# A change to a kernel

A Trainium2 kernel in raw Bass. Each change is traced through the code before it is run; then its result is given, and at the end why.

## The inputs

From the reference program:

~~~python
D_MODEL = 1024
BATCH = 1
SEQ = 128
DEPTH = 2
DEC_BATCH = 1
DEC_SEQ = 128
PAST_LEN = 128
GRID_W = 64
N_EVEN = (DEPTH + 1) // 2
N_ODD = DEPTH // 2
EPS = 1e-6
SSD_HEADS = 16
SSD_HEAD_DIM = 64
D_SSD = SSD_HEADS * SSD_HEAD_DIM
SSD_GROUPS = 2
SSD_STATE = 128
SSD_CONV = 5
SSD_CHUNK = 128
CONV_DIM = D_SSD + 2 * SSD_GROUPS * SSD_STATE
ATT_HEADS = 16
ATT_KV_HEADS = 4
ATT_REP = ATT_HEADS // ATT_KV_HEADS
ATT_HEAD_DIM = 64
D_ATT = ATT_HEADS * ATT_HEAD_DIM
ATT_KV_DIM = ATT_KV_HEADS * ATT_HEAD_DIM
WINDOW = 128
ATT_BLOCK = 128
ATT_SCALE = ATT_HEAD_DIM ** -0.5
ROPE_BASE = 10000.0
GLA_HEADS = 4
GLA_DK = D_MODEL // 2
GLA_DV = D_MODEL
GLA_HEAD_K = GLA_DK // GLA_HEADS
GLA_HEAD_V = GLA_DV // GLA_HEADS
GLA_LOWRANK = 16
GLA_GATE_NORM = 16.0
GLA_CHUNK = 64
N_EXPERT_GROUPS = 4
EXPERTS_PER_GROUP = 4
N_EXPERTS = N_EXPERT_GROUPS * EXPERTS_PER_GROUP
TOP_K = 2
D_EXPERT = 512
D_IN_EVEN = D_SSD + CONV_DIM + 2 * SSD_HEADS + D_ATT + 2 * ATT_KV_DIM
~~~

The reference program's inputs, by name, type and shape:

~~~text
x_prompt: float32 [1, 128, 1024]
x_sample: float32 [1, 128, 1024]
cache_k_attn: float32 [1, 1, 128, 4, 64]
cache_v_attn: float32 [1, 1, 128, 4, 64]
state_ssd_fwd: float32 [1, 1, 16, 64, 128]
state_ssd_bwd: float32 [1, 1, 16, 64, 128]
state_gla_fwd: float32 [1, 1, 4, 128, 256]
state_gla_bwd: float32 [1, 1, 4, 128, 256]
c: float32 [1, 1024]
c_ctx: float32 [1024]
w_ada: float32 [2, 1024, 6144]
b_ada: float32 [2, 6144]
norm_mix_w: float32 [2, 1024]
norm_ffn_w: float32 [2, 1024]
w_in_even: float32 [1, 1024, 4128]
conv_w: float32 [1, 5, 1536]
conv_b: float32 [1, 1536]
dt_bias_fwd: float32 [1, 16]
dt_bias_bwd: float32 [1, 16]
a_log_fwd: float32 [1, 16]
a_log_bwd: float32 [1, 16]
d_skip: float32 [1, 16]
ssd_norm_w: float32 [1, 1024]
attn_sink: float32 [1, 16]
w_out_even: float32 [1, 2048, 1024]
w_in_odd: float32 [1, 1024, 3104]
w_gk2_fwd: float32 [1, 16, 512]
b_gk_fwd: float32 [1, 512]
w_gk2_bwd: float32 [1, 16, 512]
b_gk_bwd: float32 [1, 512]
gla_norm_w: float32 [1, 256]
w_out_odd: float32 [1, 1024, 1024]
w_router_group: float32 [2, 1024, 4]
b_router_group: float32 [2, 4]
w_router_expert: float32 [2, 1024, 16]
b_router_expert: float32 [2, 16]
w_gate_exp: float32 [2, 16, 1024, 512]
w_up_exp: float32 [2, 16, 1024, 512]
w_down_exp: float32 [2, 16, 512, 1024]
final_norm_w: float32 [1024]
~~~

## The kernel

This version passes the check below. Parts that the changes do not touch are left out, as marked.

~~~python
from contextlib import ExitStack
import numpy as np
import concourse.bass as bass
from concourse import mybir
F32 = mybir.dt.float32
ACT = mybir.ActivationFunctionType
ALU = mybir.AluOpType
AX = mybir.AxisListType
P = 128
D = 1024
KT = D // P
T = 256
NS = 2
GRID_W = 64
EPS = 1e-6
HEADS, HP, NST = 16, 64, 128
CONV_TILES = 12
TAPS = 5
KVH = 4
SCALE = 0.125
LOWRANK = 16
GH, GK, GV, CH = 4, 128, 256, 64
GLA_SCALE = float(GK) ** -0.5
NE, FE = 16, 512
FT = FE // P
CHUNK = 2048
RING = 6
PER_EXPERT = 6
PAIRS = NE // 2
CAP = 64
PAIR_ORDER = [(a, c) for a in range(2) for c in range(4)] + [(a, c) for a in range(2) for c in (4, 5)]
assert 2 * PER_EXPERT % RING == 0 and RING >= PER_EXPERT
COMBOS = ((0, 0, 0), (0, 0, 1), (0, 1, 1), (0, 1, 0), (1, 0, 0), (1, 1, 1))
BADA, NMIX, NFFN = 0, 96, 112
CONVW, CONVB, SSDN, GLAN, FINN, CVEC, CCTX = 128, 188, 200, 208, 210, 218, 226
(IDENT, ONES, MEAN_D, MEAN_V, LE, GE, GT, LT, BLE, BGE, BGT, BLT, COS, SIN, ROT, IOTA) = range(16)
NCONST = 17
ADA = 384
FAR = 1024.0
# ... lines 40 to 64 left out
DTX, DTA, DTT, DTE, DTU, DTL, DT, TE, WS = 0, 64, 128, 192, 256, 320, 384, 448, 480
CBM = 512
MX, NEGM, RSUM, SNKD, SNKE, RINV = 0, 16, 32, 48, 64, 80
(LG, GMAX, OHG, GEX, EPR, EL, EMX, OH1, P2, M2, OH2, DEN, GPR, LOC, CMB, VAL, VMX, SEL, RK, CNT) = \
    (0, 40, 48, 56, 64, 96, 104, 120, 128, 136, 144, 152, 156, 160, 192, 224, 232, 256, 288, 320)
def build(nc, A, O):
    with ExitStack() as ctx:
        def sb(name, shape):
            return ctx.enter_context(nc.sbuf_tensor(name, shape, F32))
        sems = {}
        def S(name):
            if name not in sems:
                sems[name] = ctx.enter_context(nc.semaphore(name))
            return sems[name]
        ring = sb("ring", [P, RING, CHUNK])
        cst = sb("cst", [P, NCONST, P])
# ... lines 81 to 85 left out
        mods = sb("mods", [P, 2, 48, NS])
# ... lines 87 to 109 left out
        need = ctx.enter_context(nc.sbuf_tensor("need", [P, 2], mybir.dt.int32))
        pref = sb("pref", [P, 4])
        eps = sb("eps", [P, 1])
        ps = ctx.enter_context(nc.psum_tensor("ps", [P, 8, 512], F32))
        zero = rows[:, :, :].rearrange("p a b -> p (a b)")
        def C(n):
            return cst[:, n, :]
        def W(i):
            return wide[:, i, :]
# ... lines 119 to 122 left out
        U = xpf[:, 0:2048]
        KTC, KTL, KTP = xpf[:, 0:512], xpf[:, 512:1024], xpf[:, 1024:1536]
        QR, KR = xpf[:, 1536:2560], xpf[:, 2560:3072]
        ATT = xpf[:, 0:1024].rearrange("p (s h t) -> p s h t", s=NS, h=GH)
        ATB = xpf[:, 1024:2048].rearrange("p (s h t) -> p s h t", s=NS, h=GH)
        CT = W(0).rearrange("p (i t) -> p i t", i=PAIRS)
        DISP, DISW = W(2), W(3)
        HG = W(1)[:, 0:1024].rearrange("p (k c) -> p k c", k=KT)
        YS = W(1)[:, 1024:2048]
        HACT = W(4)[:, 0:512].rearrange("p (a f c) -> p a f c", a=2, f=FT)
        SIL = W(4)[:, 512:1024].rearrange("p (a f c) -> p a f c", a=2, f=FT)
        YT = W(5)[:, 0:1024].rearrange("p (m a c) -> p m a c", m=KT, a=2)
        O_HG = W(4)[:, 1024:1536].rearrange("p (k c) -> p k c", k=KT)
        O_ACT, O_SIL = (W(4)[:, c:c + 256].rearrange("p (f c) -> p f c", f=FT) for c in (1536, 1792))
        O_YT = W(5)[:, 1024:1536].rearrange("p (m c) -> p m c", m=KT)
        O_CT = W(5)[0:CAP, 1536:1792]
        O_DISP, O_DISW = W(5)[:, 1792:1920], W(5)[:, 1920:2048]
        O_YS = W(1)[0:CAP, 0:1024]
        def tk(s):
            return slice(s * P, (s + 1) * P)
        def heads(ap, n=HEADS):
            return ap.rearrange("p (h w) -> p h w", h=n)
        w_in = (A["w_in_even"][0], A["w_in_odd"][0])
        w_out = (A["w_out_even"][0], A["w_out_odd"][0])
        IN = ([1024 + 256 * i for i in range(6)] + [3616, 3872] + [2592 + 256 * i for i in range(4)]
              + [256 * i for i in range(4)],
              [256 * i for i in range(12)])
        n_ada = 6 * D // 256
        n_first = 2 * D // 256
        n_out = (w_out[0].shape[0] // 256, w_out[1].shape[0] // 256)
        per_pair = n_ada // PAIRS
        a_slots = ((W(0), W(1), W(3)), tuple(x[:, :, :].rearrange("p k t -> p (k t)") for x in (zs, yatt, qT)))
        a_sums = (W(4).rearrange("p (c g n) -> p c g n", c=4, g=NS), xbf[:, 0:3 * 512].rearrange("p (c g n) -> p c g n", c=3, g=NS))
        def dve_tiles(n):
            return 5 if n < n_first else 6 if n < n_ada else KT
        def summed(n, rounds=0):
            return rounds * (per_pair * KT * NS) + NS * sum(dve_tiles(x) for x in range(n + 1))
        pos, at = {}, 0
        for name, n in (("in0", len(IN[0])), ("out0", n_out[0]), ("moe0", NE * PER_EXPERT), ("in1", len(IN[1])), ("out1", n_out[1]), ("moe1", NE * PER_EXPERT)):
            pos[name] = at
            at += n
        def slot(n, k):
            return ring[:, n % RING, :].rearrange("p (k n) -> p k n", k=k)
        def wait_landed(pe, n, rounds=0):
            pe.wait_ge(S(f"landed{n % RING}"), rounds * 16 + 16 * (n // RING + 1))
        def stepper(eng, name):
            count = [0]
            def step(ins):
                count[0] += 1
                ins.then_inc(S(name), 1)
                eng.wait_ge(S(name), count[0])
            return step
        def place(i, n):
            return (i % 2) * (n // 2) + i // 2
        def mm(pe, out, lhsT, rhs, first, last, shared=False):
            return pe.matmul(out, lhsT, rhs, start=first, stop=last, skip_group_check=shared)
        block = ctx.enter_context(nc.Block())
        @block.sync
        def _(sp):
            def load(n, src, k, rounds=0):
                sp.dma_start(slot(n, k), src).then_inc(S(f"landed{n % RING}"), 16)
            def wait_free(n, rounds=0):
                sp.wait_ge(S("slot_used"), rounds * RING + (n + 1 - RING))
            def ada(l, c):
                if l == 0:
                    n, rounds = c, 0
                else:
                    n, (rounds, c) = n_ada + c[1], (c[0], c[0] * per_pair + c[1])
                if l or n >= 3:
                    sp.wait_ge(S("mac_summed"), rounds * per_pair + (n - 2))
                src = A["w_ada"][l].rearrange("(k p) n -> p k n", p=P)[:, :, bass.ds(c * 256, 256)]
                sp.dma_start(a_slots[l][n % 3].rearrange("p (k n) -> p k n", k=KT), src).then_inc(S(f"ada_landed{n % 3}"), 16)
            def w_in_load(l, j):
                n = pos[f"in{l}"] + j
                if n >= RING:
                    wait_free(n)
                load(n, w_in[l][:, IN[l][j]:IN[l][j] + 256].rearrange("(k p) n -> p k n", p=P), KT)
# ... lines 200 to 205 left out
            for l in range(2):
# ... lines 207 to 214 left out
                wd = A["w_down_exp"][l].rearrange("e (j k p) d -> p e j k d", p=P, k=2)
                def expert(e, c, n):
                    if c < 4:
                        src = wgu[c // 2][:, bass.ds(e, 1), :, (c % 2) * 256:(c % 2 + 1) * 256]
                        return slot(n, KT), src.rearrange("p a k f -> p (a k) f")
                    src = wd[:, bass.ds(e, 1), c - 4, :, :]
                    return slot(n, 2), src.rearrange("p a k d -> p (a k) d")
                if l == 0:
                    sp.wait_ge(S("slot_used"), pos["out0"] + n_out[0])
                with sp.Fori(0, PAIRS) as i:
                    for n, (a, c) in enumerate(PAIR_ORDER):
                        if l == 0 and n in (2, 4, 6):
                            ada(1, (i, n // 2 - 1))
                        wait_free(base + n, i * (2 * PER_EXPERT // RING))
                        dst, src = expert(i * 2 + a, c, base + n)
                        sp.dma_start(dst, src).then_inc(S(f"landed{(base + n) % RING}"), 16)
                sp.wait_ge(S("need"), l + 1)
                most = sp.value_load(need[0:1, l:l + 1], min_val=0, max_val=T)
                with sp.If(most > CAP):
                    sp.wait_ge(S("slot_used"), base + NE * PER_EXPERT)
                    with sp.Fori(0, NE) as e:
                        with sp.Fori(1, T // CAP) as r:
                            it = e * (T // CAP - 1) + r
                            for c in range(PER_EXPERT):
                                sp.wait_ge(S(f"o{l}_used"), it * PER_EXPERT + (c + 1 - PER_EXPERT))
                                dst, src = expert(e, c, c)
                                sp.dma_start(dst, src).then_inc(S(f"o{l}_landed{c}"), 16)
                    sp.wait_ge(S(f"o{l}_used"), (NE * (T // CAP - 1) + 1) * PER_EXPERT)
            for s in range(NS):
                sp.wait_ge(S("y_tok"), 2 * s + 2)
                sp.dma_start(O[s][0], xtok[:, s, :]).then_inc(S("y_stored"), 16)
            sp.wait_ge(S("y_stored"), 32)
        O_STEPS = 6
        SMALL = 16 * (7 + 8 + 2 + 1 + 4)
        @block.gpsimd
        def _(pool):
            def load(dst, src):
                pool.dma_start(dst, src).then_inc(S("small_in"), 16)
            def spread(src, n):
                return src.rearrange("(a n) -> a n", a=1).broadcast_to([P, n])
# ... lines 255 to 291 left out
        def _(pe):
            def used(ins):
                ins.then_inc(S("slot_used"), 1)
            def turn(out, in_, n=P):
                return pe.transpose(out, in_, cst[0:n, IDENT, 0:n])
# ... lines 297 to 305 left out
            def ada(bank, col, sums, n, rounds=0):
                direct = range(dve_tiles(n), KT)
                if direct:
                    w = a_slots[0][n % 3].rearrange("p (k n) -> p k n", k=KT)
                    pe.wait_ge(S(f"ada_landed{n % 3}"), 16 * (n // 3 + 1))
                for m in range(2):
                    for k in direct:
                        mm(pe, ps[:, bank, col + 2 * m:col + 2 * m + 2], w[:, k, m * P:(m + 1) * P], csilu[:, k, :], k == direct[0], False, shared=True)
                    if m == 0:
                        pe.wait_ge(S("mac"), summed(n, rounds))
                    for g in range(NS):
                        last = mm(pe, ps[:, bank, col + 2 * m + g:col + 2 * m + g + 1], sums[:, g, m * P:(m + 1) * P], cst[:, ONES, 0:1], not direct, True, shared=True)
                last.then_inc(S("mac_summed"), 1)
            def ada0(n):
                ada(0, ADA + 4 * n, a_sums[0][:, n % 4], n)
            def norm(i):
                pe.wait_ge(S("sq"), i + 1)
                if i == 0:
                    pe.wait_ge(S("mods"), 1)
                for k in range(KT):
                    last = mm(pe, ps[:, 0, 0:T], C(MEAN_D), hT[:, k, :], k == 0, k == KT - 1)
                last.then_inc(S("ss"), 1)
            def project(n, b, by_token):
                wait_landed(pe, n)
                for m in range(2):
                    for k in range(KT):
                        if by_token:
                            last = mm(pe, ps[:, b, m * T:(m + 1) * T], hT[:, k, tk(m)], slot(n, KT)[:, k, :], k == 0, k == KT - 1)
                        else:
                            last = mm(pe, ps[:, b, m * T:(m + 1) * T], slot(n, KT)[:, k, m * P:(m + 1) * P], hT[:, k, :], k == 0, k == KT - 1)
                used(last)
# ... lines 337 to 349 left out
            def out_project(l, src):
                for c in range(n_out[l]):
                    n = pos[f"out{l}"] + c
                    wait_landed(pe, n)
                    for k in range(2):
                        t = 2 * c + k
                        for m in range(KT):
                            last = mm(pe, ps[:, 4 + m // 2, (m % 2) * T:(m % 2 + 1) * T], slot(n, 2)[:, k, m * P:(m + 1) * P],
                                      src(t), t == 0 and m % 2 == 0, t == 2 * n_out[l] - 1, shared=True)
                    used(last)
# ... lines 360 to 551 left out
            def moe(l):
# ... lines 553 to 578 left out
                    last.then_inc(S("ct_raw"), 1)
                pe.wait_ge(S("ct"), 4 * l + 4)
                base = pos[f"moe{l}"]
                def gate_up(bank, x, n0, wait, mark, cap=CAP):
                    for c in range(4):
                        wait(n0 + c)
                        for m in range(2):
                            o = (c // 2) * FT * cap + (2 * (c % 2) + m) * cap
                            for k in range(KT):
                                last = mm(pe, ps[:, bank, o:o + cap], slot(n0 + c, KT)[:, k, m * P:(m + 1) * P], x[:, k, :], k == 0, k == KT - 1)
                        mark(last)
                def down(bank, x, n0, wait, mark, cap=CAP):
                    wait(n0)
                    wait(n0 + 1)
                    for m in range(KT):
                        for f in range(FT):
                            last = mm(pe, ps[:, bank, m * cap:(m + 1) * cap], slot(n0 + f // 2, 2)[:, f % 2, m * P:(m + 1) * P], x[:, f, :], f == 0, f == FT - 1)
                            if m == KT - 1 and f % 2:
                                mark(last)
                def gather(i):
                    for k in range(KT):
                        for s in range(NS):
                            last = mm(pe, ps[:, k // 4, (k % 4) * P:(k % 4 + 1) * P], xtok[:, s, k * P:(k + 1) * P],
                                      DISP[:, bass.ds(i * P + s * D, P)], s == 0, s == 1)
                    last.then_inc(S("gathered"), 1)
                def turn_out():
                    for k in range(KT):
                        last = turn(ps[:, k // 4, (k % 4) * P:(k % 4 + 1) * P], YT[:, k].rearrange("p a c -> p (a c)"))
                    last.then_inc(S("ys_raw"), 1)
                def scatter(i):
                    for m in range(KT):
                        last = mm(pe, ps[:, 4 + m // 2, (m % 2) * T:(m % 2 + 1) * T], YS[:, m * P:(m + 1) * P],
                                  CT[:, bass.ds(i, 1), :], False, False, shared=True)
                    last.then_inc(S("scattered"), 1)
                def pair(i, first=False, final=False):
                    def wait(n):
                        wait_landed(pe, n, i * (2 * PER_EXPERT // RING))
                    done = i + (l * PAIRS)
                    pe.wait_ge(S("hg"), done * 2 + 2)
                    if not first:
                        pe.wait_ge(S("yt0"), done)
                    gate_up(2, HG[:, :, 0:CAP], base, wait, used)
                    if not first:
                        pe.wait_ge(S("yt1"), done)
                        turn_out()
                    gate_up(3, HG[:, :, CAP:2 * CAP], base + 4, wait, used)
                    pe.wait_ge(S("hact"), done * 2 + 1)
                    if l == 0:
                        for c in range(per_pair):
                            ada(2, 4 * c, a_sums[1][:, c], n_ada + c, i)
                    if not first:
                        pe.wait_ge(S("ys"), done * 2)
                        scatter(i - 1)
                    if not final:
                        gather(i + 1)
                    if l == 0:
                        pe.wait_ge(S("mods"), i + 3)
                    down(2, HACT[:, 0], base + 8, wait, used)
                    pe.wait_ge(S("hact"), done * 2 + 2)
                    down(3, HACT[:, 1], base + 10, wait, used)
                gather(0)
                pair(0, first=True)
                with pe.Fori(1, PAIRS - 1) as i:
                    pair(i)
                pair(PAIRS - 1, final=True)
                pe.wait_ge(S("yt0"), (l + 1) * PAIRS)
                pe.wait_ge(S("yt1"), (l + 1) * PAIRS)
                turn_out()
                pe.wait_ge(S("ys"), (l + 1) * PAIRS * 2)
                scatter(PAIRS - 1)
                pe.wait_ge(S("need"), l + 1)
                most = pe.value_load(need[0:1, l:l + 1], min_val=0, max_val=T)
                with pe.If(most > CAP):
                    pe.sem_inc(S(f"o{l}_used"), PER_EXPERT)
                    with pe.Fori(0, NE) as e:
                        with pe.Fori(1, T // CAP) as r:
                            it = e * (T // CAP - 1) + r
                            def wait(n):
                                pe.wait_ge(S(f"o{l}_landed{n % RING}"), it * 16)
                            def mark(ins):
                                ins.then_inc(S(f"o{l}_used"), 1)
                            pe.wait_ge(S(f"o{l}_v"), it * O_STEPS + (1 - O_STEPS))
                            for k in range(KT):
                                for s in range(NS):
                                    last = mm(pe, ps[:, 0, k * CAP:(k + 1) * CAP], xtok[:, s, k * P:(k + 1) * P],
                                              O_DISP[:, s * CAP:(s + 1) * CAP], s == 0, s == 1)
                            last.then_inc(S(f"o{l}_p"), 1)
                            for s in range(NS):
                                last = mm(pe, ps[0:CAP, 1, tk(s)], O_DISW[:, s * CAP:(s + 1) * CAP], C(IDENT), True, True)
                            last.then_inc(S(f"o{l}_p"), 1)
                            pe.wait_ge(S(f"o{l}_v"), it * O_STEPS + (3 - O_STEPS))
                            gate_up(2, O_HG, 0, wait, mark)
                            pe.wait_ge(S(f"o{l}_v"), it * O_STEPS + (4 - O_STEPS))
                            down(3, O_ACT, 4, wait, mark)
                            pe.wait_ge(S(f"o{l}_v"), it * O_STEPS + (5 - O_STEPS))
                            for k in range(KT):
                                last = mm(pe, ps[0:CAP, k // 4, (k % 4) * P:(k % 4 + 1) * P], O_YT[:, k, :], C(IDENT), True, True)
                            last.then_inc(S(f"o{l}_p"), 1)
                            pe.wait_ge(S(f"o{l}_v"), it * O_STEPS)
                            for m in range(KT):
                                last = mm(pe, ps[:, 4 + m // 2, (m % 2) * T:(m % 2 + 1) * T], O_YS[:, m * P:(m + 1) * P],
                                          O_CT, False, False, shared=True)
                            last.then_inc(S(f"o{l}_p"), 1)
            pe.wait_ge(S("csilu"), 2)
            for n in range(n_first):
# ... lines 684 to 699 left out
        def _(act):
            def load(dst, src, name):
                act.dma_start(dst, src).then_inc(S(name), 16)
# ... lines 703 to 722 left out
            def norm(i):
                act.wait_ge(S("x_ready"), i + 1)
                if i == 3:
                    act.wait_ge(S("gla_stored"), 32)
                act.activation(hT[:, :, :], xT[:, :, :], ACT.Square).then_inc(S("sq"), 1)
                act.wait_ge(S("eps"), 1)
                act.wait_ge(S("ss"), i + 1)
                act.activation(rstd[:, 0, :], ps[:, 0, 0:T], ACT.Sqrt, bias=eps[:, :]).then_inc(S("rms"), 1)
# ... lines 731 to 847 left out
            def moe(l):
# ... lines 849 to 852 left out
                for g in range(4):
                    act.wait_ge(S("htok_raw"), 4 * l + g + 1)
                    act.activation(xtok[:, g // 2, (g % 2) * 512:(g % 2 + 1) * 512], ps[:, g, :], ACT.Copy).then_inc(S("htok"), 1)
                for q in range(4):
                    act.wait_ge(S("ct_raw"), 4 * l + q + 1)
                    act.activation(W(0)[:, q * 512:(q + 1) * 512], ps[:, q, :], ACT.Copy).then_inc(S("ct"), 1)
                base = pos[f"moe{l}"]
                def hg(n):
                    act.wait_ge(S("gathered"), n)
                    act.activation(W(1)[:, 0:512], ps[:, 0, :], ACT.Copy).then_inc(S("hg"), 1)
                def ys(n):
                    act.wait_ge(S("ys_raw"), n)
                    act.activation(YS[:, 0:512], ps[:, 0, :], ACT.Copy).then_inc(S("ys"), 1)
                def silu(i, a):
                    act.wait_ge(S("slot_used"), i * (2 * PER_EXPERT) + (base + 4 * a + 4))
                    act.activation(SIL[:, a], ps[:, 2 + a, 0:256].rearrange("p (f c) -> p f c", f=FT), ACT.Silu).then_inc(S("sil"), 1)
                def pair(i, first=False, final=False):
                    done = i + (l * PAIRS)
                    silu(i, 0)
                    if not first:
                        ys(done)
                    silu(i, 1)
                    if not final:
                        hg(done + 2)
                    act.wait_ge(S("slot_used"), i * (2 * PER_EXPERT) + (base + 10))
                    act.activation(YT[:, :, 0, :], ps[:, 2, :].rearrange("p (m c) -> p m c", m=KT), ACT.Copy).then_inc(S("yt0"), 1)
                hg(l * PAIRS + 1)
                pair(0, first=True)
                with act.Fori(1, PAIRS - 1) as i:
                    pair(i)
                pair(PAIRS - 1, final=True)
                ys((l + 1) * PAIRS)
                act.wait_ge(S("need"), l + 1)
                most = act.value_load(need[0:1, l:l + 1], min_val=0, max_val=T)
                with act.If(most > CAP):
                    with act.Fori(1, NE * (T // CAP - 1) + 1) as it:
                        act.wait_ge(S(f"o{l}_used"), it * PER_EXPERT + 4)
                        act.activation(O_SIL, ps[:, 2, 0:256].rearrange("p (f c) -> p f c", f=FT), ACT.Silu).then_inc(S(f"o{l}_a"), 1)
            norm(0)
            even()
            norm(1)
# ... lines 894 to 899 left out
            for g in range(4):
                act.wait_ge(S("y_turned"), g + 1)
                act.activation(xtok[:, g // 2, (g % 2) * 512:(g % 2 + 1) * 512], ps[:, 1 + g, :], ACT.Copy).then_inc(S("y_tok"), 1)
            act.wait_ge(S("cache_stored"), 32)
        @block.vector
        def _(dve):
            step = stepper(dve, "dve_step")
            tt, ts, stt = dve.tensor_tensor, dve.tensor_scalar, dve.scalar_tensor_tensor
            def t2(c, n, s=NS):
                return tiny[:, c:c + s * n].rearrange("p (s n) -> p s n", s=s)
# ... lines 910 to 922 left out
            dve.wait_ge(S("x_ready"), 1)
            def ada(l, n, rounds=0):
                src = a_slots[l][n % 3].rearrange("p (k n) -> p k n", k=KT)
                dve.wait_ge(S(f"ada_landed{n % 3}"), rounds * 16 + 16 * (n // 3 + 1))
                before = (n - 3) if l == 0 else (n - 2)
                if before > 0:
                    dve.wait_ge(S("mac_summed"), rounds * per_pair + before)
                start = summed(n - 1) if n else 0
                for k in range(dve_tiles(n)):
                    for g in range(NS):
                        out = a_sums[l][:, n % 4 if l == 0 else n % 3, g]
                        c = csilu[:, k, g:g + 1]
                        if k:
                            dve.wait_ge(S("mac"), rounds * (per_pair * KT * NS) + (start + 2 * k + g - 1))
                            ins = stt(out, src[:, k, :], c, out, ALU.mult, ALU.add)
                        else:
                            ins = ts(out, src[:, k, :], c, None, ALU.mult)
                        ins.then_inc(S("mac"), 1)
            def scales(l, c, w):
                return stt(mods[:, l, c:c + 8], mods[:, l, c:c + 8], 1.0,
                           feat[:, w + 8 * l:w + 8 * l + 8][:, :, None].broadcast_to([P, 8, NS]), ALU.add, ALU.mult)
            def ada0_done(n0, n1):
                dve.wait_ge(S("mac_summed"), n1)
                tt(mods[:, 0, 2 * n0:2 * n1], ps[:, 0, ADA + 4 * n0:ADA + 4 * n1].rearrange("p (r s) -> p r s", s=NS),
                   feat[:, BADA + 2 * n0:BADA + 2 * n1][:, :, None].broadcast_to([P, 2 * (n1 - n0), NS]), ALU.add).then_inc(S("mods"), 1)
                dve.wait_ge(S("mods"), 1 if n0 == 0 else 2)
                step(scales(0, *((8, NMIX) if n0 == 0 else (32, NFFN))))
            def norm(i):
                dve.wait_ge(S("rms"), i + 1)
                step(dve.reciprocal(rstd[:, 0, :], rstd[:, 0, :]))
                step(tt(hT[:, :, :], xT[:, :, :], rstd[:, 0:1, :].broadcast_to([P, KT, T]), ALU.mult))
                if i == 4:
                    for k in range(KT):
                        last = ts(hT[:, k, :], hT[:, k, :], feat[:, FINN + k:FINN + k + 1], None, ALU.mult)
                        if k < KT - 1:
                            step(last)
                else:
                    l, c = i // 2, 24 * (i % 2)
                    for k in range(KT):
                        for s in range(NS):
                            last = ts(hT[:, k, tk(s)], hT[:, k, tk(s)], mods[:, l, c + 8 + k, s:s + 1], mods[:, l, c + k, s:s + 1], ALU.mult, ALU.add)
                            if (k, s) != (KT - 1, 1):
                                step(last)
                last.then_inc(S("h_ready"), 1)
                dve.wait_ge(S("h_ready"), i + 1)
            def residual(l, c, count):
                for k in range(KT):
                    for s in range(NS):
                        last = stt(xT[:, k, tk(s)], ps[:, 4 + k // 2, (k % 2) * T + s * P:(k % 2) * T + (s + 1) * P],
                                   mods[:, l, c + k, s:s + 1], xT[:, k, tk(s)], ALU.mult, ALU.add)
                        if (k, s) != (KT - 1, 1):
                            step(last)
                last.then_inc(S("x_ready"), 1)
                dve.wait_ge(S("x_ready"), count)
# ... lines 977 to 1078 left out
                    def eo(c):
                        return tiny[:, c:c + nh].rearrange("p (a i) -> p a i", a=2)
# ... lines 1081 to 1110 left out
                    def h4(i):
                        return W(i)[:, c * 512:(c + 1) * 512].rearrange("p (h t) -> p h t", h=GH)
# ... lines 1113 to 1161 left out
            def first_of_max(dst, src, mx):
                p4 = pref[:, None, :].broadcast_to([P, NS, 4])
                step(tt(t2(VAL, 4), src, mx.broadcast_to([P, NS, 4]), ALU.is_equal))
                step(tt(t2(VAL, 4), t2(VAL, 4), p4, ALU.mult))
                step(dve.tensor_reduce(tiny[:, VMX:VMX + 2], t2(VAL, 4), AX.X, ALU.max))
                step(tt(dst, t2(VAL, 4), t2(VMX, 1).broadcast_to([P, NS, 4]), ALU.is_equal))
            def moe(l):
# ... lines 1169 to 1222 left out
                base = pos[f"moe{l}"]
                def hg(n):
                    dve.wait_ge(S("gathered"), n)
                    dve.tensor_copy(W(1)[:, 512:1024], ps[:, 1, :]).then_inc(S("hg"), 1)
                def ys(n):
                    dve.wait_ge(S("ys_raw"), n)
                    dve.tensor_copy(YS[:, 512:1024], ps[:, 1, :]).then_inc(S("ys"), 1)
                def hidden(done, a):
                    dve.wait_ge(S("sil"), done * 2 + (a + 1))
                    tt(HACT[:, a], SIL[:, a], ps[:, 2 + a, 256:512].rearrange("p (f c) -> p f c", f=FT), ALU.mult).then_inc(S("hact"), 1)
                def pair(i, first=False, final=False):
                    done = i + (l * PAIRS)
                    if l == 0:
                        ada(1, n_ada, i)
                        ada(1, n_ada + 1, i)
                    hidden(done, 0)
                    if not first:
                        ys(done)
                    if l == 0:
                        ada(1, n_ada + 2, i)
                    hidden(done, 1)
                    if l == 0:
                        n = 2 * per_pair
                        dve.wait_ge(S("mac_summed"), i * per_pair + (n_ada + per_pair))
                        tt(mods[:, 1, bass.ds(i * n, n), :], ps[:, 2, 0:2 * n].rearrange("p (r s) -> p r s", s=NS),
                           feat[:, bass.ds(i * n + (BADA + 48), n)][:, :, None].broadcast_to([P, n, NS]), ALU.add).then_inc(S("mods"), 1)
                    if not final:
                        hg(done + 2)
                    dve.wait_ge(S("slot_used"), i * (2 * PER_EXPERT) + (base + 12))
                    dve.tensor_copy(YT[:, :, 1, :], ps[:, 3, :].rearrange("p (m c) -> p m c", m=KT)).then_inc(S("yt1"), 1)
                hg(l * PAIRS + 1)
                pair(0, first=True)
                with dve.Fori(1, PAIRS - 1) as i:
                    pair(i)
                pair(PAIRS - 1, final=True)
                ys((l + 1) * PAIRS)
                if l == 0:
                    dve.wait_ge(S("mods"), 2 + PAIRS)
                    step(scales(1, 8, NMIX))
                    step(scales(1, 32, NFFN))
                dve.wait_ge(S("scattered"), PAIRS * (l + 1))
                dve.wait_ge(S("need"), l + 1)
                most = dve.value_load(need[0:1, l:l + 1], min_val=0, max_val=T)
                with dve.If(most > CAP):
                    with dve.Fori(0, NE) as e:
                        with dve.Fori(1, T // CAP) as r:
# ... lines 1269 to 1273 left out
                            tt(dp, iota[:, None, :].broadcast_to([P, NS, CAP]), rk.broadcast_to([P, NS, CAP]), ALU.is_equal).then_inc(S(f"o{l}_d"), 1)
                            dve.wait_ge(S(f"o{l}_d"), it)
                            tt(dw, dp, cw.broadcast_to([P, NS, CAP]), ALU.mult).then_inc(S(f"o{l}_v"), 1)
                            dve.wait_ge(S(f"o{l}_p"), it * 4 + (1 - 4))
                            dve.tensor_copy(O_HG, ps[:, 0, :].rearrange("p (k c) -> p k c", k=KT)).then_inc(S(f"o{l}_v"), 1)
                            dve.wait_ge(S(f"o{l}_p"), it * 4 + (2 - 4))
                            dve.tensor_copy(O_CT, ps[0:CAP, 1, 0:T]).then_inc(S(f"o{l}_v"), 1)
                            dve.wait_ge(S(f"o{l}_a"), it)
                            tt(O_ACT, O_SIL, ps[:, 2, 256:512].rearrange("p (f c) -> p f c", f=FT), ALU.mult).then_inc(S(f"o{l}_v"), 1)
                            dve.wait_ge(S(f"o{l}_used"), it * PER_EXPERT + PER_EXPERT)
                            dve.tensor_copy(O_YT, ps[:, 3, :].rearrange("p (m c) -> p m c", m=KT)).then_inc(S(f"o{l}_v"), 1)
                            dve.wait_ge(S(f"o{l}_p"), it * 4 + (3 - 4))
                            dve.tensor_copy(O_YS, ps[0:CAP, 0:2, :].rearrange("p a b -> p (a b)")).then_inc(S(f"o{l}_v"), 1)
                            dve.wait_ge(S(f"o{l}_p"), it * 4)
                residual(l, 40, 2 * l + 3)
            dve.wait_ge(S("csilu"), 2)
# ... lines 1290 to 1301 left out
_INS = ['x_prompt', 'x_sample', 'cache_k_attn', 'cache_v_attn', 'state_ssd_fwd', 'state_ssd_bwd', 'state_gla_fwd',
# ... lines 1303 to 1306 left out
_OUTS = [(1, 128, 1024), (1, 128, 1024), (1, 1, 128, 4, 64), (1, 1, 128, 4, 64), (1, 1, 16, 64, 128), (1, 1, 16, 64, 128),
         (1, 1, 4, 128, 256), (1, 1, 4, 128, 256)]
def kernel(**inputs):
# ... lines 1310 to 1313 left out
    for name in _INS:
        a = np.ascontiguousarray(inputs[name])
        arrays[f"in_{name}_dram"] = a
        args[name] = nc.dram_tensor(f"in_{name}_dram", a.shape, F32, kind="ExternalInput").ap()
    arrays["in_consts_dram"] = constants()
    args["consts"] = nc.dram_tensor("in_consts_dram", (P, NCONST, P), F32, kind="ExternalInput").ap()
    outs = [nc.dram_tensor(f"out_{i}_dram", shape, F32, kind="ExternalOutput").ap() for i, shape in enumerate(_OUTS)]
# ... lines 1321 to 1324 left out
~~~

## The check

Each version is built for the chip and then run in the instruction-level simulator with its race detector on. The run must end, and the outputs must be finite and agree with the reference within bounds. A version can fail by a data race, a semaphore race, a deadlock, NaN or inf, wrong values, a read of memory that it has not written, or a refusal by the build. The simulator fills memory that was never written with NaN and refuses most reads of bytes that still belong to an earlier tile.

## Change 1, to the kernel above

~~~diff
--- before.py
+++ after.py
@@ -28,7 +28,7 @@
 PER_EXPERT = 6
 PAIRS = NE // 2
 CAP = 64
-PAIR_ORDER = [(a, c) for a in range(2) for c in range(4)] + [(a, c) for a in range(2) for c in (4, 5)]
+PAIR_ORDER = [(a, c) for c in range(PER_EXPERT) for a in range(2)]
 assert 2 * PER_EXPERT % RING == 0 and RING >= PER_EXPERT
 COMBOS = ((0, 0, 0), (0, 0, 1), (0, 1, 1), (0, 1, 0), (1, 0, 0), (1, 1, 1))
 BADA, NMIX, NFFN = 0, 96, 112
@@ -129,12 +129,11 @@
         DISP, DISW = W(2), W(3)
         HG = W(1)[:, 0:1024].rearrange("p (k c) -> p k c", k=KT)
         YS = W(1)[:, 1024:2048]
-        HACT = W(4)[:, 0:512].rearrange("p (a f c) -> p a f c", a=2, f=FT)
-        SIL = W(4)[:, 512:1024].rearrange("p (a f c) -> p a f c", a=2, f=FT)
-        YT = W(5)[:, 0:1024].rearrange("p (m a c) -> p m a c", m=KT, a=2)
+        HACT, SIL = W(4)[:, 0:FE], W(4)[:, FE:2 * FE]
+        HT = W(5)[:, 0:FE].rearrange("p (f c) -> p f c", f=FT)
         O_HG = W(4)[:, 1024:1536].rearrange("p (k c) -> p k c", k=KT)
-        O_ACT, O_SIL = (W(4)[:, c:c + 256].rearrange("p (f c) -> p f c", f=FT) for c in (1536, 1792))
-        O_YT = W(5)[:, 1024:1536].rearrange("p (m c) -> p m c", m=KT)
+        O_ACT, O_SIL = W(5)[0:CAP, 512:1024], W(5)[0:CAP, 1024:1536]
+        O_HT = W(4)[:, 1536:1792].rearrange("p (f c) -> p f c", f=FT)
         O_CT = W(5)[0:CAP, 1536:1792]
         O_DISP, O_DISW = W(5)[:, 1792:1920], W(5)[:, 1920:2048]
         O_YS = W(1)[0:CAP, 0:1024]
@@ -215,8 +214,8 @@
                 wd = A["w_down_exp"][l].rearrange("e (j k p) d -> p e j k d", p=P, k=2)
                 def expert(e, c, n):
                     if c < 4:
-                        src = wgu[c // 2][:, bass.ds(e, 1), :, (c % 2) * 256:(c % 2 + 1) * 256]
-                        return slot(n, KT), src.rearrange("p a k f -> p (a k) f")
+                        src = wgu[c // 2][:, bass.ds(e, 1), 4 * (c % 2):4 * (c % 2) + 4, :]
+                        return slot(n, 4), src.rearrange("p a k f -> p (a k) f")
                     src = wd[:, bass.ds(e, 1), c - 4, :, :]
                     return slot(n, 2), src.rearrange("p a k d -> p (a k) d")
                 if l == 0:
@@ -579,32 +578,35 @@
                     last.then_inc(S("ct_raw"), 1)
                 pe.wait_ge(S("ct"), 4 * l + 4)
                 base = pos[f"moe{l}"]
-                def gate_up(bank, x, n0, wait, mark, cap=CAP):
-                    for c in range(4):
-                        wait(n0 + c)
-                        for m in range(2):
-                            o = (c // 2) * FT * cap + (2 * (c % 2) + m) * cap
-                            for k in range(KT):
-                                last = mm(pe, ps[:, bank, o:o + cap], slot(n0 + c, KT)[:, k, m * P:(m + 1) * P], x[:, k, :], k == 0, k == KT - 1)
-                        mark(last)
-                def down(bank, x, n0, wait, mark, cap=CAP):
-                    wait(n0)
-                    wait(n0 + 1)
-                    for m in range(KT):
-                        for f in range(FT):
-                            last = mm(pe, ps[:, bank, m * cap:(m + 1) * cap], slot(n0 + f // 2, 2)[:, f % 2, m * P:(m + 1) * P], x[:, f, :], f == 0, f == FT - 1)
-                            if m == KT - 1 and f % 2:
-                                mark(last)
+                def gate_or_up(bank, xs, n0, wait, mark):
+                    na = len(xs)
+                    for c in range(2):
+                        for a in range(na):
+                            wait(n0 + c * na + a)
+                        for k in range(4):
+                            for a, x in enumerate(xs):
+                                last = mm(pe, ps[a * CAP:(a + 1) * CAP, bank, :], x[:, 4 * c + k, :], slot(n0 + c * na + a, 4)[:, k, :],
+                                          c == 0 and k == 0, c == 1 and k == 3)
+                                if k == 3:
+                                    mark(last)
+                def down(bank, xs, n0, wait, mark):
+                    na = len(xs)
+                    for c in range(2):
+                        for a in range(na):
+                            wait(n0 + c * na + a)
+                        for k in range(2):
+                            for b in range(2):
+                                for a, x in enumerate(xs):
+                                    last = mm(pe, ps[a * CAP:(a + 1) * CAP, bank + b, :], x[:, 2 * c + k, :],
+                                              slot(n0 + c * na + a, 2)[:, k, b * 512:(b + 1) * 512], c == 0 and k == 0, c == 1 and k == 1)
+                                    if k == 1 and b == 1:
+                                        mark(last)
                 def gather(i):
                     for k in range(KT):
                         for s in range(NS):
                             last = mm(pe, ps[:, k // 4, (k % 4) * P:(k % 4 + 1) * P], xtok[:, s, k * P:(k + 1) * P],
                                       DISP[:, bass.ds(i * P + s * D, P)], s == 0, s == 1)
                     last.then_inc(S("gathered"), 1)
-                def turn_out():
-                    for k in range(KT):
-                        last = turn(ps[:, k // 4, (k % 4) * P:(k % 4 + 1) * P], YT[:, k].rearrange("p a c -> p (a c)"))
-                    last.then_inc(S("ys_raw"), 1)
                 def scatter(i):
                     for m in range(KT):
                         last = mm(pe, ps[:, 4 + m // 2, (m % 2) * T:(m % 2 + 1) * T], YS[:, m * P:(m + 1) * P],
@@ -615,35 +617,33 @@
                         wait_landed(pe, n, i * (2 * PER_EXPERT // RING))
                     done = i + (l * PAIRS)
                     pe.wait_ge(S("hg"), done * 2 + 2)
+                    x = [HG[:, :, a * CAP:(a + 1) * CAP] for a in range(2)]
+                    gate_or_up(2, x, base, wait, used)
+                    if l == 0:
+                        pe.wait_ge(S("mods"), i + 2)
+                    gate_or_up(3, x, base + 4, wait, used)
                     if not first:
-                        pe.wait_ge(S("yt0"), done)
-                    gate_up(2, HG[:, :, 0:CAP], base, wait, used)
-                    if not first:
-                        pe.wait_ge(S("yt1"), done)
-                        turn_out()
-                    gate_up(3, HG[:, :, CAP:2 * CAP], base + 4, wait, used)
-                    pe.wait_ge(S("hact"), done * 2 + 1)
+                        pe.wait_ge(S("ys"), done * 2)
+                    if not final:
+                        gather(i + 1)
+                    pe.wait_ge(S("hact"), done + 1)
+                    for f in range(FT):
+                        last = turn(ps[:, 2, f * P:(f + 1) * P], HACT[:, f * P:(f + 1) * P])
+                    last.then_inc(S("ht_raw"), 1)
                     if l == 0:
                         for c in range(per_pair):
-                            ada(2, 4 * c, a_sums[1][:, c], n_ada + c, i)
+                            ada(3, 4 * c, a_sums[1][:, c], n_ada + c, i)
                     if not first:
-                        pe.wait_ge(S("ys"), done * 2)
                         scatter(i - 1)
+                    pe.wait_ge(S("ht"), done + 1)
                     if not final:
-                        gather(i + 1)
-                    if l == 0:
-                        pe.wait_ge(S("mods"), i + 3)
-                    down(2, HACT[:, 0], base + 8, wait, used)
-                    pe.wait_ge(S("hact"), done * 2 + 2)
-                    down(3, HACT[:, 1], base + 10, wait, used)
+                        pe.wait_ge(S("hg"), done * 2 + 4)
+                    down(0, [HT[:, :, a * CAP:(a + 1) * CAP] for a in range(2)], base + 8, wait, used)
                 gather(0)
                 pair(0, first=True)
                 with pe.Fori(1, PAIRS - 1) as i:
                     pair(i)
                 pair(PAIRS - 1, final=True)
-                pe.wait_ge(S("yt0"), (l + 1) * PAIRS)
-                pe.wait_ge(S("yt1"), (l + 1) * PAIRS)
-                turn_out()
                 pe.wait_ge(S("ys"), (l + 1) * PAIRS * 2)
                 scatter(PAIRS - 1)
                 pe.wait_ge(S("need"), l + 1)
@@ -667,13 +667,14 @@
                                 last = mm(pe, ps[0:CAP, 1, tk(s)], O_DISW[:, s * CAP:(s + 1) * CAP], C(IDENT), True, True)
                             last.then_inc(S(f"o{l}_p"), 1)
                             pe.wait_ge(S(f"o{l}_v"), it * O_STEPS + (3 - O_STEPS))
-                            gate_up(2, O_HG, 0, wait, mark)
+                            gate_or_up(2, [O_HG], 0, wait, mark)
+                            gate_or_up(3, [O_HG], 2, wait, mark)
                             pe.wait_ge(S(f"o{l}_v"), it * O_STEPS + (4 - O_STEPS))
-                            down(3, O_ACT, 4, wait, mark)
+                            for f in range(FT):
+                                last = mm(pe, ps[:, 1, f * CAP:(f + 1) * CAP], O_ACT[:, f * P:(f + 1) * P], cst[0:CAP, IDENT, 0:CAP], True, True)
+                            last.then_inc(S(f"o{l}_p"), 1)
                             pe.wait_ge(S(f"o{l}_v"), it * O_STEPS + (5 - O_STEPS))
-                            for k in range(KT):
-                                last = mm(pe, ps[0:CAP, k // 4, (k % 4) * P:(k % 4 + 1) * P], O_YT[:, k, :], C(IDENT), True, True)
-                            last.then_inc(S(f"o{l}_p"), 1)
+                            down(2, [O_HT], 4, wait, mark)
                             pe.wait_ge(S(f"o{l}_v"), it * O_STEPS)
                             for m in range(KT):
                                 last = mm(pe, ps[:, 4 + m // 2, (m % 2) * T:(m % 2 + 1) * T], O_YS[:, m * P:(m + 1) * P],
@@ -860,34 +861,31 @@
                 def hg(n):
                     act.wait_ge(S("gathered"), n)
                     act.activation(W(1)[:, 0:512], ps[:, 0, :], ACT.Copy).then_inc(S("hg"), 1)
-                def ys(n):
-                    act.wait_ge(S("ys_raw"), n)
+                def ys(i):
+                    act.wait_ge(S("slot_used"), i * (2 * PER_EXPERT) + (base + 12))
                     act.activation(YS[:, 0:512], ps[:, 0, :], ACT.Copy).then_inc(S("ys"), 1)
-                def silu(i, a):
-                    act.wait_ge(S("slot_used"), i * (2 * PER_EXPERT) + (base + 4 * a + 4))
-                    act.activation(SIL[:, a], ps[:, 2 + a, 0:256].rearrange("p (f c) -> p f c", f=FT), ACT.Silu).then_inc(S("sil"), 1)
                 def pair(i, first=False, final=False):
                     done = i + (l * PAIRS)
-                    silu(i, 0)
                     if not first:
-                        ys(done)
-                    silu(i, 1)
+                        ys(i - 1)
+                    act.wait_ge(S("slot_used"), i * (2 * PER_EXPERT) + (base + 4))
+                    act.activation(SIL, ps[:, 2, :], ACT.Silu).then_inc(S("sil"), 1)
                     if not final:
                         hg(done + 2)
-                    act.wait_ge(S("slot_used"), i * (2 * PER_EXPERT) + (base + 10))
-                    act.activation(YT[:, :, 0, :], ps[:, 2, :].rearrange("p (m c) -> p m c", m=KT), ACT.Copy).then_inc(S("yt0"), 1)
+                    act.wait_ge(S("ht_raw"), done + 1)
+                    act.activation(HT, ps[:, 2, :].rearrange("p (f c) -> p f c", f=FT), ACT.Copy).then_inc(S("ht"), 1)
                 hg(l * PAIRS + 1)
                 pair(0, first=True)
                 with act.Fori(1, PAIRS - 1) as i:
                     pair(i)
                 pair(PAIRS - 1, final=True)
-                ys((l + 1) * PAIRS)
+                ys(PAIRS - 1)
                 act.wait_ge(S("need"), l + 1)
                 most = act.value_load(need[0:1, l:l + 1], min_val=0, max_val=T)
                 with act.If(most > CAP):
                     with act.Fori(1, NE * (T // CAP - 1) + 1) as it:
-                        act.wait_ge(S(f"o{l}_used"), it * PER_EXPERT + 4)
-                        act.activation(O_SIL, ps[:, 2, 0:256].rearrange("p (f c) -> p f c", f=FT), ACT.Silu).then_inc(S(f"o{l}_a"), 1)
+                        act.wait_ge(S(f"o{l}_used"), it * PER_EXPERT + 2)
+                        act.activation(O_SIL, ps[0:CAP, 2, :], ACT.Silu).then_inc(S(f"o{l}_a"), 1)
             norm(0)
             even()
             norm(1)
@@ -1224,38 +1222,32 @@
                 def hg(n):
                     dve.wait_ge(S("gathered"), n)
                     dve.tensor_copy(W(1)[:, 512:1024], ps[:, 1, :]).then_inc(S("hg"), 1)
-                def ys(n):
-                    dve.wait_ge(S("ys_raw"), n)
+                def ys(i):
+                    dve.wait_ge(S("slot_used"), i * (2 * PER_EXPERT) + (base + 12))
                     dve.tensor_copy(YS[:, 512:1024], ps[:, 1, :]).then_inc(S("ys"), 1)
-                def hidden(done, a):
-                    dve.wait_ge(S("sil"), done * 2 + (a + 1))
-                    tt(HACT[:, a], SIL[:, a], ps[:, 2 + a, 256:512].rearrange("p (f c) -> p f c", f=FT), ALU.mult).then_inc(S("hact"), 1)
                 def pair(i, first=False, final=False):
                     done = i + (l * PAIRS)
+                    if not first:
+                        ys(i - 1)
                     if l == 0:
-                        ada(1, n_ada, i)
-                        ada(1, n_ada + 1, i)
-                    hidden(done, 0)
-                    if not first:
-                        ys(done)
-                    if l == 0:
-                        ada(1, n_ada + 2, i)
-                    hidden(done, 1)
+                        for c in range(per_pair):
+                            ada(1, n_ada + c, i)
+                    dve.wait_ge(S("sil"), done + 1)
+                    dve.wait_ge(S("slot_used"), i * (2 * PER_EXPERT) + (base + 8))
+                    tt(HACT, SIL, ps[:, 3, :], ALU.mult).then_inc(S("hact"), 1)
+                    if not final:
+                        hg(done + 2)
                     if l == 0:
                         n = 2 * per_pair
                         dve.wait_ge(S("mac_summed"), i * per_pair + (n_ada + per_pair))
-                        tt(mods[:, 1, bass.ds(i * n, n), :], ps[:, 2, 0:2 * n].rearrange("p (r s) -> p r s", s=NS),
+                        tt(mods[:, 1, bass.ds(i * n, n), :], ps[:, 3, 0:2 * n].rearrange("p (r s) -> p r s", s=NS),
                            feat[:, bass.ds(i * n + (BADA + 48), n)][:, :, None].broadcast_to([P, n, NS]), ALU.add).then_inc(S("mods"), 1)
-                    if not final:
-                        hg(done + 2)
-                    dve.wait_ge(S("slot_used"), i * (2 * PER_EXPERT) + (base + 12))
-                    dve.tensor_copy(YT[:, :, 1, :], ps[:, 3, :].rearrange("p (m c) -> p m c", m=KT)).then_inc(S("yt1"), 1)
                 hg(l * PAIRS + 1)
                 pair(0, first=True)
                 with dve.Fori(1, PAIRS - 1) as i:
                     pair(i)
                 pair(PAIRS - 1, final=True)
-                ys((l + 1) * PAIRS)
+                ys(PAIRS - 1)
                 if l == 0:
                     dve.wait_ge(S("mods"), 2 + PAIRS)
                     step(scales(1, 8, NMIX))
@@ -1279,11 +1271,12 @@
                             dve.wait_ge(S(f"o{l}_p"), it * 4 + (2 - 4))
                             dve.tensor_copy(O_CT, ps[0:CAP, 1, 0:T]).then_inc(S(f"o{l}_v"), 1)
                             dve.wait_ge(S(f"o{l}_a"), it)
-                            tt(O_ACT, O_SIL, ps[:, 2, 256:512].rearrange("p (f c) -> p f c", f=FT), ALU.mult).then_inc(S(f"o{l}_v"), 1)
+                            dve.wait_ge(S(f"o{l}_used"), it * PER_EXPERT + 4)
+                            tt(O_ACT, O_SIL, ps[0:CAP, 3, :], ALU.mult).then_inc(S(f"o{l}_v"), 1)
+                            dve.wait_ge(S(f"o{l}_p"), it * 4 + (3 - 4))
+                            dve.tensor_copy(O_HT, ps[:, 1, 0:T].rearrange("p (f c) -> p f c", f=FT)).then_inc(S(f"o{l}_v"), 1)
                             dve.wait_ge(S(f"o{l}_used"), it * PER_EXPERT + PER_EXPERT)
-                            dve.tensor_copy(O_YT, ps[:, 3, :].rearrange("p (m c) -> p m c", m=KT)).then_inc(S(f"o{l}_v"), 1)
-                            dve.wait_ge(S(f"o{l}_p"), it * 4 + (3 - 4))
-                            dve.tensor_copy(O_YS, ps[0:CAP, 0:2, :].rearrange("p a b -> p (a b)")).then_inc(S(f"o{l}_v"), 1)
+                            dve.tensor_copy(O_YS, ps[0:CAP, 2:4, :].rearrange("p a b -> p (a b)")).then_inc(S(f"o{l}_v"), 1)
                             dve.wait_ge(S(f"o{l}_p"), it * 4)
                 residual(l, 40, 2 * l + 3)
             dve.wait_ge(S("csilu"), 2)
~~~

### Trace

1. Hunks in order.
 - `PAIR_ORDER` becomes c-major: n = 2c + a.
 - Views: `HACT`, `SIL` = W(4) 0:512, 512:1024; `HT` = W(5) 0:512; `O_ACT`, `O_SIL` = W(5)[0:64] 512:1024, 1024:1536; `O_HT` = W(4) 1536:1792. `YT`, `O_YT` go.
 - `expert`: gate/up loads take 4 k-tiles by 512 columns.
 - PE: `gate_or_up`, a new `down`, no `turn_out`, a reordered `pair` with banks 2, 3 and 0/1, semaphores `ht_raw` and `ht`; overflow branch likewise.
 - ACT: `ys`, silu over bank 2, the `HT` copy. DVE: `ys`, one `hact`, adaLN sums read from bank 3; overflow copies.

2. Do load and use indices agree? Gate reads n0+c*2+a with n0 = base: 0..3. Up reads 4..7 and down 8..11. The order puts (a,0),(a,1) at 0..3, (a,2),(a,3) at 4..7 and (a,4),(a,5) at 8..11. `slot(n, 4)` is [128,4,512] = 2048 floats, with k-tiles 4*(c%2)..+3, matching `x[:, 4 * c + k, :]`. The definition of `wgu` is left out; its old use, with all k in dim 2 and f in dim 3, fixes its layout. Indices agree.

3. Can a ring slot be overwritten early? Marks fall at k == 3 for a=0 then a=1, and in down at k == 1, b == 1, a=0 then a=1, so `slot_used` rises in n order, 12 per pair. `wait_free(base+n, 2i)` asks 12i+base+n-5. For i=0, n=6 that is base+1, the mark of n=0. For i=7, n=11 it is base+90, the mark of item 89, counted from zero (pair 7, n=5). Each slot's previous load has been consumed, since matmuls complete in program order by the Trainium skill's TensorE page.

4. Do interleaved accumulation groups spoil each other? Experts a=0 and a=1 write partitions 0:64 and 64:128 of one bank, each with start at c=k=0. The skill's PSUM page makes the zero region a bank times the written quadrants: {0,1} against {2,3}, which are independent. Width 512 is one bank. In down, banks 0 and 1 get separate groups with four terms each. Different column tiles may share a bank. These calls use `shared=False`, so the group check is on; a check that ignored partitions would object, and no printed line shows such behaviour. Output start 64 with M=64 is an aligned column position.

5. Data shapes. Gate gives [128 slots,512], SIL the same, `HACT` the same. Four transposes give bank 2 [features, f*128+slot]; `HT[:, 2c+k, a*64:...]` is [128,64]. Down yields slots by 1024 in banks 0/1, and `YS` halves come from banks 0 and 1. Scatter uses YS rows a*64+c, the row order the old `YT` view "(a c)" gave. Values agree.

6. Bank 2. Gate at pair i overwrites the transposes read by ACT in pair i-1; `wait_ge(S("ht"), done + 1)` stood before the earlier down. The transpose overwrites gate data after `hact`, which itself waited on `sil`. For i=0, `ct >= 4l+4` covers the earlier copy. Ordered.

7. Bank 3. Up overwrites the sums of pair i-1 read by DVE. `mods` is 2 after layer 0's two batches and 2+i before pair i; PE waits i+2 (2 at i=0, 5 at i=3, 9 at i=7). The `hact` read is done before PE's `ada(3, ...)` because of `hact >= done+1`. With l=1 no sums are written and the previous `hact` wait suffices. The sums occupy columns 0:12, each a single overwriting matmul from 128 weight columns, so their repeated start flags lose nothing.

8. Banks 0/1: could gather(i+1) meet unread down output of i-1? PE waits `ys >= done*2`. ACT and DVE each run ys(i-1) first in pair i, upon slot_used >= 12(i-1)+base+12. At i=1, l=0 it is base+12 and ys reaches 2. Then down(i) waits hg >= 2*done+4, both copies of gather(i+1). In the final pair there is no gather and the ys wait covers the banks. The last ys(7) asks base+96, and PE waits ys 16(l+1) before the last scatter. One engine cannot supply both increments, since its next ys needs down(i).

9. SBUF reuse. `HG` is overwritten after `gathered`, issued after gate and up of the same pair. `YS` at ys(i-1) was read by scatter(i-2), before down(i-1) on PE and hence before slot_used. `SIL(i)` follows gate(i), which follows `hact` of i-1. `HACT(i)` waits for up(i), later than the transposes of i-1. `HT(i)` waits ht_raw(i), after down(i-1). Each removed wait (yt0, yt1, hact*2, ys_raw) belonged to a removed buffer or has one of these substitutes. Earlier users of W(4) and W(5) are partly left out; the first `HT` write follows DVE's `hact`, hence DVE's prior work.

10. Circular waits? PE: gate, mods, up, ys, gather, hact, transpose, ada, scatter, ht, hg, down. ACT: ys(i-1), silu, hg, HT. DVE: ys(i-1), ada x3, hact, hg, mods. ACT's hg needs gather, which precedes PE's hact wait; PE's ada needs `mac` from DVE work placed before hact; DVE's last wait needs only PE's ada. DVE's three ada calls ask mac_summed 3i+22, 3i+23, 3i+24, all supplied by pair i-1 (24+3i in total). SP issues the third ada load before n=6; reaching it needs free slots up to n=5, meaning pair i-1 fully used. PE in pair i-1 needs no load of pair i. No cycle.

11. Overflow branch. o_used starts at 6 and gains 2+2+2; ACT waits 6it+2 (gate), DVE 6it+4 (up), 6it+6 (down). o_p order is gather, weights, transpose, scatter: DVE waits 4it-3, 4it-2, 4it-1, 4it. o_v order is dw, HG, CT, ACT, HT, YS; PE waits entries 1, 3, 4, 5, 6. The transpose has K=64, output [128,64] into bank 1 after the CT copy. Down writes banks 2/3 after both were read, and `O_YS` is copied from 2:4. `O_CT` at 1536 begins where `O_SIL` ends; `O_HT` begins where `O_HG` ends. SP's slot waits match c-order marks. Clean, taken or not.

12. Legality and coverage: `HACT` multiply has one PSUM input, all writes are fp32, and every element of SIL, HACT, HT and YS is written before its read.

13. No fault found in the printed lines. The riskiest access is the two interleaved start groups in one bank, closed by `ps[a * CAP:(a + 1) * CAP, bank, :]` keeping them in separate quadrants; next comes banks 0/1 shared by gather and down, closed by the `ys` and `hg` waits. The remaining doubt is the group check and the left-out lines. A pass is forecast.

Verdict before the run: it passes the check (chance of passing: 82 in 100).

### Result

The version passed the check.

## Why change 1 passed

A near version failed with a data race:

~~~text
PsumBankConflict: PSUM bank conflict (core 0): Activation READ(ps) and the earlier DVE READ(ps) both use PSUM bank 2, partitions 0-31, and nothing orders them: the earlier instruction is DVE instruction #581 and engine Activation is only synchronized with DVE instructions through #579.
Prior Instruction I-4968 : DVE TensorCopy wait:S[ht_raw]>=1 out=[dt.float32@wide_set+10496:[[12288, 128], [1, 256]]] in=[dt.float32@ps_set+1280:[[4096, 128], [1, 256]]]  update:S[ht]++1
[cut]
~~~

From that version to this one:

~~~diff
--- before.py
+++ after.py
@@ -636,5 +636,5 @@
                     if not first:
                         scatter(i - 1)
-                    pe.wait_ge(S("ht"), done * 2 + 2)
+                    pe.wait_ge(S("ht"), done + 1)
                     if not final:
                         pe.wait_ge(S("hg"), done * 2 + 4)
@@ -874,5 +874,5 @@
                         hg(done + 2)
                     act.wait_ge(S("ht_raw"), done + 1)
-                    act.activation(HT[:, 0:2], ps[:, 2, 0:2 * P].rearrange("p (f c) -> p f c", f=2), ACT.Copy).then_inc(S("ht"), 1)
+                    act.activation(HT, ps[:, 2, :].rearrange("p (f c) -> p f c", f=FT), ACT.Copy).then_inc(S("ht"), 1)
                 hg(l * PAIRS + 1)
                 pair(0, first=True)
@@ -1238,6 +1238,4 @@
                     if not final:
                         hg(done + 2)
-                    dve.wait_ge(S("ht_raw"), done + 1)
-                    dve.tensor_copy(HT[:, 2:4], ps[:, 2, 2 * P:4 * P].rearrange("p (f c) -> p f c", f=2)).then_inc(S("ht"), 1)
                     if l == 0:
                         n = 2 * per_pair
~~~

The place most easily broken is the copy of the transposed hidden state out of bank 2. PE fills all 512 columns and signals `ht_raw` once, so two engines waiting on it could read together. Here one engine reads: `act.activation(HT, ps[:, 2, :].rearrange("p (f c) -> p f c", f=FT), ACT.Copy)`. The loop's other reader of bank 2 is also ACT, the Silu. DVE reads bank 3 instead, for `HACT` and the adaLN sums, and banks 0 and 1 are split between ACT and DVE.

The near version gave columns 0:256 to ACT and 256:512 to DVE. The message names the DVE half: `ps_set+1280` is bank 2, column 256, with `wait:S[ht_raw]>=1`. The Activation read is not named by instruction; likely it is the other half, in pair 0 of layer 0. Both waited only on PE.

The rule comes from the message and from the Trainium skill's PSUM page: two engines in one bank and quadrant must be ordered, reads against reads and disjoint columns included. The page adds that such reads mostly return wrong data on trn2. With one copier, `ht` rises once per pair, which `pe.wait_ge(S("ht"), done + 1)` matches. PE overwrites bank 2 with the next gate only after that wait. A chip run of this version is not run.

The trace in hindsight. The forecast was right. Steps 6 to 8 decided it by tracing each bank's writer against its reader. The recounts hold: `mods` 2, 5 and 9, slot wait base+90, `ys` threshold base+96, `mac_summed` 3i+22 to 3i+24. Step 6 names ACT as the reader of the transposes but never asks whether two engines read one bank, which is the near version's fault. Step 2 inferred the layout of the left-out `wgu`. Step 9 left earlier users of W(4) and W(5) partly unseen. The pass settles, for the simulator, the group check doubted in steps 4 and 13, and the `wgu` layout.

To carry over. When a change moves or splits PSUM evacuation, list for each bank which engines read it after the same signal: disjoint columns do not make an unordered ACT and DVE read of one bank and quadrant safe.
